# A change to a kernel

A Trainium2 kernel in raw Bass. Each change is traced through the code before it is run; then its result is given, and at the end why.

## The inputs

From the reference program:

~~~python
D_MODEL = 1024
BATCH = 1
SEQ = 1024
DEPTH = 2
CHUNK = 64
Q_BLOCK = 128
N_MIXERS = 2
BRANCH_WIDTH = D_MODEL
IN_WIDTH = 4 * BRANCH_WIDTH
SB_HEADS = 16
SB_HEAD_DIM = BRANCH_WIDTH // SB_HEADS
DIFF_HEADS = 8
DIFF_HEAD_DIM = BRANCH_WIDTH // (2 * DIFF_HEADS)
N_DIFF_LAYERS = DEPTH // N_MIXERS
ALIBI_MAX_EXP = 8.0
RMS_EPS = 1e-6
NEG_INF = -1e30
kernel_name = "hybrid_stickbreak_diffattn_adaln_trunk"
_drawn_inputs = setup_inputs
def setup_inputs(seed: int = 0) -> dict:
    key = jax.random.key(seed)
    ks = jax.random.split(key, 12)
    d = D_MODEL
    f = jnp.float32
    x = jax.random.normal(ks[0], (BATCH, SEQ, d), f)
    c = jax.random.normal(ks[1], (BATCH, d), f)
    w_ada = jax.random.normal(ks[2], (DEPTH, d, 3 * d), f) * (0.5 * d ** -0.5)
    b_ada = jax.random.normal(ks[3], (DEPTH, 3 * d), f) * 0.01
    g_pre = 1.0 + 0.1 * jax.random.normal(ks[4], (DEPTH, d), f)
    g_post = 1.0 + 0.1 * jax.random.normal(ks[5], (DEPTH, d), f)
    w_in = jax.random.normal(ks[6], (DEPTH, d, IN_WIDTH), f) * d ** -0.5
    w_out = jax.random.normal(ks[7], (DEPTH, BRANCH_WIDTH, d), f) * BRANCH_WIDTH ** -0.5
    diff_lambda = 0.1 * jax.random.normal(ks[8], (N_DIFF_LAYERS, 4, DIFF_HEAD_DIM), f)
    diff_subln = 1.0 + 0.1 * jax.random.normal(ks[9], (N_DIFF_LAYERS, 2 * DIFF_HEAD_DIM), f)
    return {"x": x, "c": c, "w_ada": w_ada, "b_ada": b_ada, "g_pre": g_pre, "g_post": g_post,
            "w_in": w_in, "w_out": w_out, "diff_lambda": diff_lambda, "diff_subln": diff_subln}
def setup_inputs(seed=0):
    import zlib
    import numpy as np
    out = dict(_drawn_inputs(seed))
    spreads = {}
    factors = {'b_ada': 3.234}
    for name, (base, spread) in spreads.items():
        noise = np.random.default_rng([zlib.crc32(name.encode()), seed]).standard_normal(out[name].shape)
        drawn = base * np.exp(spread * noise) if base else spread * noise
        out[name] = __import__('jax').numpy.asarray(drawn.astype(out[name].dtype))
    for name, factor in factors.items():
        out[name] = (out[name] * factor).astype(out[name].dtype)
    return out
~~~

## The kernel

This version passes the check below. Parts that the changes do not touch are left out, as marked.

~~~python
import math
import concourse.bass as bass
from concourse import mybir
F32 = mybir.dt.float32
F32R = mybir.dt.float32r
BF16 = mybir.dt.bfloat16
I32 = mybir.dt.int32
ALU = mybir.AluOpType
ACT = mybir.ActivationFunctionType
AX = mybir.AxisListType
P = 128
D = 1024
S = 1024
KT = D // P
NT = S // P
HALF = 512
PAIRS = D // P
HD = 64
GW = 2 * P
# ... lines 20 to 26 left out
AHEAD = NT // 2
MULS = 3
# ... lines 29 to 35 left out
def shares(total, weights):
    whole, acc, cut = sum(weights), 0, [0]
    for w in weights:
        acc += w
        cut.append(round(total * acc / whole))
    return list(zip(cut[:-1], cut[1:]))
# ... lines 42 to 51 left out
def trunk(nc, x, c, w_ada, b_ada, g_pre, g_post, w_in, w_out, diff_lambda, diff_subln, out):
    base = (nc.sbuf_base + 63) // 64 * 64
# ... lines 54 to 89 left out
    at = [204.125]
# ... lines 91 to 109 left out
    m["pm"] = [nc.alloc_psum_tensor(f"bank{i}", [P, HALF], F32) for i in range(8)]
# ... lines 111 to 120 left out
    outp = [OutProjection(nc, m, sb, 0, (6, 7, 4, 5, 2, 3, 0, 1), sems)]
    outp.append(OutProjection(nc, m, sb, 1, tuple(range(NT)), sems, outp[0]))
# ... lines 123 to 128 left out
class Prologue:
    PIECE = 4 * P
    OPS = KT + 1
    LOW = KT // 2
    LINKS = 3 * 2
    T = ((0, 1), (6, 7), (0, 1), (6, 7), (6, 7), (4, 1), (6, 7), (4, 1))
    WARM = (24, 12)
    ACC = ((3, 4), (0, 1), (6, 7))
    ROWS = ((0, KT), (KT, 3 * KT * DEPTH), (7 * KT, KT * DEPTH), (9 * KT, KT * DEPTH), (11 * KT, 1))
# ... lines 138 to 175 left out
    def units(self, phase):
        low, high = range(self.LOW), range(self.LOW, KT)
# ... lines 178 to 205 left out
    def gpsimd(self, pool):
# ... lines 207 to 216 left out
        nc.gpsimd.affine_select(out=m["mask_b"][:, :], in_=m["mask_b"][:, :], compare_op=ALU.is_gt, fill=NEG,
                                base=0, pattern=[[-1, P]], channel_multiplier=1).then_inc(self.consts, 1)
# ... lines 219 to 226 left out
    def scalar(self, act):
        nc, m, st = self.nc, self.m, self.m["stat"]
        inputs = self.inputs
        rows = (inputs["c"].rearrange("b (k p) -> (b k) p", p=P), inputs["b_ada"].rearrange("l (k p) -> (l k) p", p=P),
                inputs["g_pre"].rearrange("l (k p) -> (l k) p", p=P), inputs["g_post"].rearrange("l (k p) -> (l k) p", p=P),
                inputs["diff_subln"])
        for (at, n), source in zip(self.ROWS, rows):
# ... lines 234 to 257 left out
        def weights_hi(kind, signal):
            act.wait_ge(signal, 16)
            nc.scalar.activation(self.w_hi[kind][:, :, :], self.w_raw[kind][:, :, :],
                                 ACT.Copy).then_inc(self.proj.hi_done, 1)
# ... lines 262 to 302 left out
    def vector(self, dve):
# ... lines 304 to 346 left out
        def modulate(phase):
            units, first = self.units(phase)
# ... lines 349 to 365 left out
        rows = [self.vec_t[:, at:at + n] for at, n in self.ROWS]
# ... lines 367 to 400 left out
    def tensor(self, pe):
        nc, m = self.nc, self.m
        def turn(t):
# ... lines 404 to 407 left out
            for k in range(KT):
                mm = nc.tensor.transpose(m["pm"][self.T[t][k // 4]][:, k % 4 * P:(k % 4 + 1) * P],
                                         self.xt[t][:, k * P:(k + 1) * P], m["ident"][:, :])
            mm.then_inc(self.turned, 1)
# ... lines 412 to 414 left out
        def row(n, h):
            pe.wait_ge(self.ada_in[2 * n][h], 16)
            for k in range(h * self.LOW, (h + 1) * self.LOW):
                mm = nc.tensor.matmul(self.row[0:1, :], m["cond"][:, k:k + 1], self.ada_w[2 * n][:, k, :],
                                      start=(k == 0), stop=(k == KT - 1))
            if h:
                mm.then_inc(self.row_done, 1)
        def columns(i):
# ... lines 423 to 427 left out
            for j in range(self.LOW):
# ... lines 429 to 433 left out
                mm = nc.tensor.matmul(self.cols[:, at + j:at + j + 1], w, one, start=True, stop=True)
            mm.then_inc(self.cols_done, 1)
        def project(kinds, phase, picked):
            units, first = self.units(phase)
            for n in picked:
# ... lines 439 to 441 left out
                for kind in kinds:
                    if phase == 0 and n == 0:
                        pe.wait_ge(self.proj.lo_done, done(kind))
                    for part in range(MULS):
                        w = (self.w_hi, self.w_hi, self.w_lo)[part][kind]
                        h = (m["h_hi"], m["h_lo"], m["h_hi"])[part]
                        mm = nc.tensor.matmul(m["pm"][self.ACC[kind][half]][:, :], w[:, k, :],
                                              h[:, k, half * HALF:(half + 1) * HALF],
                                              start=(k == 0 and part == 0), stop=(k == KT - 1 and part == MULS - 1))
                    if k == KT - 1:
                        mm.then_inc(self.proj.group_done, 1)
# ... lines 453 to 485 left out
class Projection:
    def __init__(self, nc, m, w_in, tag):
        self.nc, self.m, self.w_in = nc, m, w_in
        self.bank = m["pm"][6:8]
# ... lines 490 to 527 left out
    def multiply(self, pe, pair, first, last, freed=None):
        m, nc = self.m, self.nc
        for n in range(first, last):
            group, i = divmod(n, GROUP)
            kind, half = divmod(group, 2)
            k, part = divmod(i, MULS)
            if freed and kind == 3:
                k, j = divmod(n - 2 * kind * GROUP, 2 * MULS)
                half, part = divmod(j, MULS)
# ... lines 537 to 548 left out
            mm = nc.tensor.matmul(self.bank[half][:, :], w[:, k, :], h[:, k, half * HALF:(half + 1) * HALF],
                                  start=(i == 0), stop=(i == GROUP - 1))
            if i == GROUP - 1:
                mm.then_inc(self.group_done, 1)
            elif freed and kind == 3 and half == 1 and part == MULS - 1 and k % 2:
                mm.then_inc(freed, 1)
    def keep(self, engine, pair, kind, half, pack, bank=None):
# ... lines 556 to 560 left out
        dst = (self.m["uq"], self.m["uk"], self.m["uv"])[kind][:, half * HALF:(half + 1) * HALF]
        bank = bank or self.bank[half]
        if engine is self.nc.vector:
            ins = self.nc.vector.tensor_copy(dst, bank[:, :])
        else:
            ins = self.nc.scalar.activation(dst, bank[:, :], ACT.Copy)
        ins.then_inc(self.u_done, 1)
class Packing:
# ... lines 569 to 573 left out
    def rows(self, h):
        return slice(HD * h, HD * h + HD), slice(HD - HD * h, 2 * HD - HD * h)
    def hi(self, act, n):
        own, other = self.rows(n % 2)
# ... lines 578 to 580 left out
    def key_lo(self, dve, pair, h):
        own, _ = self.rows(h)
# ... lines 583 to 586 left out
    def lo(self, dve, pair, n):
        h = n % 2
        own, other = self.rows(h)
# ... lines 590 to 601 left out
class HeadPacking(Packing):
    def hi(self, act, n):
        h, part = divmod(n, 3)
        own, other = self.rows(h)
        src = self.m["uk" if part else "uq"]
        dst = self.m["k_hi" if part else "q"][h]
        self.nc.scalar.activation(dst[other if part == 2 else own, :], src[own, :], ACT.Copy).then_inc(self.hi_done, 1)
    def lo(self, dve, pair, n):
        h, part = divmod(n, 2)
        own, other = self.rows(h)
        m, v = self.m, self.nc.vector
        dve.wait_ge(self.hi_done, done(6 * pair + 3 * h + part))
        if part == 0:
# ... lines 615 to 624 left out
class FirstPair:
    GROUPS = ((0, 1), (1, 1), (2, 1), (1, 0), (0, 0), (2, 0))
    BANKS = (0, 1, 4, 3, 2, 5)
    def __init__(self, nc, m, sb, proj, outp, sems, w_in):
        self.nc, self.m, self.proj, self.outp, self.sems, self.w_in = nc, m, proj, outp, sems, w_in
# ... lines 630 to 639 left out
    def cols(self, half):
        return slice(half * HALF, (half + 1) * HALF)
    def group(self, kind, half):
        return self.GROUPS.index((kind, half))
# ... lines 644 to 648 left out
    def weights_hi(self, act):
        self.proj.first_hi(act)
        act.wait_ge(self.v_loaded, 16)
        self.nc.scalar.activation(self.v_hi[:, :, :], self.v_raw[:, :, :], ACT.Copy).then_inc(self.proj.hi_done, 1)
# ... lines 653 to 658 left out
    def turned_in(self, engine, half, k):
        if k == 0:
            engine.wait_ge(self.outp.product, self.outp.products(NT - 1, 1 - half))
            engine.wait_ge(self.sems["left_kept"], NT if half == 0 else self.outp.SEQ.index(AHEAD - 1) + 1)
        if k in (0, KT // 2):
            engine.wait_ge(self.sems["right_kept"], NT if half == 0 else self.outp.SEQ.index(AHEAD - 1) + 1)
# ... lines 665 to 670 left out
    def lo(self, dve, half, k):
        m, v = self.m, self.nc.vector
        self.turned_in(dve, half, k)
        h32 = m["h32"][k % 2][:, 0:HALF]
# ... lines 675 to 680 left out
    def project(self, pe, half, kinds, ks):
        m = self.m
        for k in ks:
            pe.wait_ge(self.hi_done, self.unit(half, k))
            pe.wait_ge(self.lo_done, self.unit(half, k))
            for kind in kinds:
# ... lines 687 to 690 left out
                bank = m["pm"][self.BANKS[self.group(kind, half)]]
                for part, (w, h) in enumerate(((w_hi, "h_hi"), (w_hi, "h_lo"), (w_lo, "h_hi"))):
                    mm = self.nc.tensor.matmul(bank[:, :], w[:, k, :], m[h][:, k, self.cols(half)],
                                               start=(k == 0 and part == 0), stop=(k == KT - 1 and part == MULS - 1))
                if k == KT - 1:
                    mm.then_inc(self.proj.group_done, 1)
    def keep(self, act, kind, half):
        at = self.group(kind, half)
# ... lines 699 to 703 left out
    def pack_hi(self, act, half, n):
        own, other = self.pack.rows(n % 2)
# ... lines 706 to 710 left out
    def pack_lo(self, dve, half, n, keys):
        h, cols = n % 2, self.cols(half)
        own, other = self.pack.rows(h)
# ... lines 714 to 726 left out
    def distances(self):
        self.nc.gpsimd.iota(self.m["dist"][:, :], pattern=[[-1, S]], base=S - P,
# ... lines 729 to 740 left out
class OutProjection:
    SEQ = (0, 1, 2, 4, 3, 5, 6, 7)
    def __init__(self, nc, m, sb, layer, order, sems, before=None):
        self.nc, self.m, self.layer, self.order, self.sems = nc, m, layer, order, sems
        self.xt = [sb(f"o{layer}_x{s}", [P, D], F32, 128 + 4 * s) for s in range(2)]
        self.gate = sb(f"o{layer}_gate", [P, D], F32, 144)
        self.parked = [sb(f"o{layer}_parked{t}", [P, D], F32, 96 + 4 * t) for t in range(AHEAD)]
        self.y_hi = [sb(f"o{layer}_ahead_hi{s}", [P, KT, P], F32R, 112 + 8 * s) for s in range(2)]
# ... lines 749 to 754 stand in the diff
            self.hi_done, self.lo_done, self.product, self.kept = (before.hi_done, before.lo_done, before.product,
                                                                   before.kept)
            self.early_hi, self.early_lo = before.early_hi, before.early_lo
            self.early_product, self.early_kept = before.early_product, before.early_kept
            return
# ... lines 760 to 773 left out
    def load_gate(self, sp, gate_rows):
        sp.dma_start(self.gate[:, :], gate_rows[self.layer:self.layer + 1, :].broadcast_to([P, D])
# ... lines 776 to 782 left out
    def weights_hi(self, act, k):
        act.wait_ge(self.weights_in[k // 2], 16 * self.layer + 16)
        self.nc.scalar.activation(self.m["wo_hi"][:, k, :], self.m["wo_raw"][:, k, :],
                                  ACT.Copy).then_inc(self.weights_hi_done, 1)
    def weights_lo(self, engine, k):
        engine.wait_ge(self.weights_hi_done, KT * self.layer + k + 1)
        engine.tensor_tensor(self.m["wo_lo"][:, k, :], self.m["wo_raw"][:, k, :],
                             self.m["wo_hi"][:, k, :].bitcast(F32), ALU.subtract).then_inc(self.weights_lo_done, 1)
    def products(self, t, h):
        at = self.SECOND.index(t) if t < AHEAD else t
        return done(2 * (NT * self.layer + at) + h)
    def splits(self, t):
        return done(NT * self.layer + (self.SECOND.index(t) if t < AHEAD else t))
    HI, LO = 2 * (KT - 1), KT - 1
# ... lines 797 to 814 stand in the diff
        if t == 0:
            act.wait_ge(pack.lo_done, done(4 * PAIRS - 1))
        elif t >= 2:
            act.wait_ge(self.early_product, self.early(t - 2, 1))
        ks = slice(0, KT - 1)
        self.nc.scalar.activation(self.y_hi[t % 2][:, ks, :], self.m["y"][:, ks, self.tokens(t)],
                                  ACT.Copy).then_inc(self.early_hi, 1)
    def early_split_lo(self, dve, t, pack):
        if t == 0:
            dve.wait_ge(pack.hi_done, done(6 * PAIRS - 1))
        dve.wait_ge(self.early_hi, AHEAD * self.layer + t + 1)
# ... lines 826 to 829 left out
    def late_bank(self, t):
        return self.m["pm"][0:2] if self.layer and t % 2 else self.bank
# ... lines 832 to 835 left out
    def split_hi(self, act, t):
        if t < AHEAD:
# ... lines 838 to 846 left out
    def split_lo(self, dve, t):
        dve.wait_ge(self.hi_done, self.splits(t))
        y = self.m["y"]
        if t < AHEAD:
            ins = self.nc.vector.tensor_tensor(self.last_row_lo(t), y[:, KT - 1, self.tokens(t)],
                                               self.last_row_hi(t).bitcast(F32), ALU.subtract)
        else:
            ins = self.nc.vector.tensor_tensor(self.y_lo[t % 2][:, :, :], y[:, :, self.tokens(t)],
                                               self.y_hi[t % 2][:, :, :].bitcast(F32), ALU.subtract)
# ... lines 856 to 871 stand in the diff
                        pe.wait_ge(proj.sz_done, done(2 * (PAIRS - 1) + h))
                    else:
# ... lines 874 to 885 stand in the diff
                    if at == 0:
                        pe.wait_ge(self.early_kept, self.early(AHEAD - 1, h))
                    elif at == 1 and scores_read:
                        pe.wait_ge(*scores_read)
                    else:
                        pe.wait_ge(self.kept, 2 * (AHEAD * self.layer + at - (2 if scores_read else 1)) + h + 1)
                signal = self.product
            if k == KT - 1:
                y = self.last_row_lo(t) if part == 2 else self.last_row_hi(t)
            else:
# ... lines 896 to 904 stand in the diff
        self.nc.scalar.activation(self.parked[t][:, h * HALF:(h + 1) * HALF], self.bank[h][:, :],
                                  ACT.Copy).then_inc(self.early_kept, 1)
    def keep(self, dve, t, h):
        dve.wait_ge(self.product, self.products(t, h))
        dve.wait_ge(self.early_kept, self.early(t, h))
# ... lines 910 to 924 stand in the diff
    def __init__(self, groups):
        self.groups = groups
        self.tiles = [(h, 2 * gg + j) for h, gg in groups for j in range(2)]
        self.ch = [len(widths(i)) for _, i in self.tiles]
        self.at = [sum(self.ch[:t]) for t in range(len(self.tiles))]
        self.chunks = sum(self.ch)
    def first(self, h):
        return [head for head, _ in self.tiles].index(h)
def stick_breaking(nc, m, pro, proj, outp, w_out, w_ada, x, gate_rows):
# ... lines 934 to 944 left out
    L, T, O = m["pm"][0:3], m["pm"][3:5], m["pm"][5]
    assert NCH % 3 == 0 and NB % 2 == 0 and LAST.chunks == NCH
# ... lines 947 to 955 left out
    def groups(p, s, first):
        g, odd = divmod(s - LAG - 2, 2)
# ... lines 958 to 960 left out
    def attention(s):
# ... lines 962 to 965 left out
        if (s - LAG) % 2 == 0:
            ns += 236 * (2 * LOOP.groups[(s - LAG - 2) // 2 % GROUPS][1] + 2)
# ... lines 968 to 971 left out
    WORK = shares(8 * GROUP, [max(0.0, STEP - c) for c in COST])
    END = [next(s for s in range(TILES) if WORK[s][1] >= (g + 1) * GROUP) for g in range(8)]
    Z_AT = [[half for half in range(2) if END[half] == s] for s in range(TILES)] + [[]] * (STEPS - TILES)
    U_AT = [[divmod(g, 2) for g in range(6) if END[2 + g] == s] for s in range(TILES)]
# ... lines 976 to 978 left out
    ADA_AT = {s: k for k, s in enumerate((5, 7, 8, 9, 11, 12, 13, 15))}
    ADA_GROUP = 6
    LAST_Z = shares(2 * GROUP, [1] * 3 + [0] * (STEPS - 3))
    LAST_Z_AT = [[0, 1] if s == 2 else [] for s in range(STEPS)]
    LAST_ADA_AT = {s: k for k, s in enumerate(range(3, 11))}
# ... lines 984 to 986 left out
    OUT_HI_AT = {2: (0, 1), 3: (2, 3, 4, 5), 4: (6, 7)}
    OUT_LO_AT = {5 + k // 2: (k, k + 1) for k in range(0, KT, 2)}
    EARLY_AT = {4: 0, 5: 1, 7: 2, 9: 3}
    MULTIPLY = shares(outp.EARLY, [0] * 5 + [2, 2, 2, 2, 3, 3, 3, 3])
    MULTIPLY += [(f + outp.EARLY, l + outp.EARLY) for f, l in shares(outp.ALL - outp.EARLY, [6, 6, 8, 8, 8, 8, 8])]
    assert len(MULTIPLY) == STEPS
    EARLY_KEPT, KEPT = outp.ended(MULTIPLY, False), outp.ended(MULTIPLY, True)
    AHEAD_AT = [{12: (2, 3), 14: (0,), 16: (1,), 18: (AHEAD,)}.get(s, ()) for s in range(STEPS)]
# ... lines 995 to 1017 left out
    def ada_columns(p):
        return 2 * KT if of(p) is LAST else 3 * KT + HALF // P * (p - 1)
# ... lines 1020 to 1022 left out
    with nc.Block() as block:
        @block.sync
        def _(sp):
# ... lines 1026 to 1029 left out
            def ada(p, *ks):
                layer, at = (1, (p - 1) * HALF) if not isinstance(p, int) else (0, 2 * D + (0 if p else HALF))
                for k in ks:
                    sp.wait_ge(ada_summed, done(KT * p + k - 1))
                    sp.dma_start(m["ada_slice"][:, :], w_ada[layer, k * P:(k + 1) * P, bass.ds(at, HALF)]
# ... lines 1035 to 1059 left out
        def _(pe):
            for q in (outp.product, proj.group_done, logits, turned, o_done, ada_done):
                pe.sem_inc(q, CREDIT)
            def score(p, t):
# ... lines 1064 to 1067 left out
                for n, (k0, w) in enumerate(widths(i)):
                    ch = of(p).at[t] + n
                    bank = L[ch % 3]
                    pe.wait_ge(gates, done(NCH * p + ch - 3))
                    diag = k0 + w == P * (i + 1)
                    nc.tensor.matmul(bank[:, 0:w], qs, m["k_hi"][h][:, k0:k0 + w], start=True, stop=False)
                    mm = nc.tensor.matmul(bank[:, 0:w], qs, m["k_lo"][h][:, k0:k0 + w], start=False, stop=not diag)
                    if diag:
                        mm = nc.tensor.matmul(bank[:, w - P:w], m["ident_b"][:, :], m["mask_b"][:, :],
                                              start=False, stop=True)
                    mm.then_inc(logits, 1)
            def turn(p, t):
# ... lines 1080 to 1082 left out
                for n, (k0, w) in enumerate(widths(i)):
                    b = batch(p, t) + n
                    pe.wait_ge(lo_done, done(NB * p + b - 2))
                    for j in range(w // P):
                        at = S - P * (i + 1) + k0 + j * P
                        mm = nc.tensor.transpose(T[b % 2][:, j * P:(j + 1) * P], a[:, at:at + P], m["ident"][:, :])
                    mm.then_inc(turned, 1)
            def values(p, g):
                h, gg = of(p).groups[g]
                pe.wait_ge(lo_done, done(last_batch(p, 2 * g + 1)))
                pe.wait_ge(y_done, done(GROUPS * p + g - 1))
                if g == ada_group(p):
                    pe.wait_ge(ada_summed, done(KT * p + KT - 1))
                    for j in range(HALF // P):
                        mm = nc.tensor.matmul(O[:, GW + j:GW + j + 1], m["ada_acc"][:, j * P:(j + 1) * P],
                                              m["ones"][:, 0:1], start=True, stop=True)
                    mm.then_inc(ada_done, 1)
                tiles = 2 * gg + 2
                for j in range(tiles):
                    c0 = P if j == tiles - 1 else 0
                    for w in (m["wt_hi"], m["wt_lo"]):
                        mm = nc.tensor.matmul(O[:, c0:GW], m["v"][h][:, j, :], w[:, j, c0:GW],
                                              start=(j == 0 and w is m["wt_hi"]),
                                              stop=(j == tiles - 1 and w is m["wt_lo"]))
                mm.then_inc(o_done, 1)
            def turn_values(p):
                for b in range(2):
                    pe.wait_ge(proj.u_done, done(6 * p + 4 + b))
                    pe.wait_ge(lo_done, done(value_batch(p, b) - 2))
                    for j in range(4):
                        at = (4 * b + j) * P
                        mm = nc.tensor.transpose(value_bank(p, b)[:, j * P:(j + 1) * P], m["uv"][:, at:at + P],
                                                 m["ident"][:, :])
                    mm.then_inc(turned, 1)
            def share(p, s, project, part):
                def cut(f, l):
                    c = f + (l - f) // (4 if s == VALUES else 2)
                    return ((f, c), (c, l))[part]
                if not project:
                    f, l = cut(*LAST_Z[s])
                    proj.multiply(pe, p, 6 * GROUP + f, 6 * GROUP + l, freed=z_freed)
                    if MULTIPLY[s][0] == 0:
# ... lines 1125 to 1163 left out
        def _(act):
# ... lines 1165 to 1178 left out
            def weights_hi(p, t):
                i = of(p).tiles[t][1]
                for n, (k0, w) in enumerate(widths(i)):
                    b = batch(p, t) + n
                    act.wait_ge(turned, done(NB * p + b))
                    if n == 0:
                        act.wait_ge(o_done, done(GROUPS * p + t // 2 - 1))
                    c0 = (t % 2) * P
                    dst = m["wt_hi"][:, k0 // P:(k0 + w) // P, c0:c0 + P]
                    nc.scalar.activation(dst, T[b % 2][:, 0:w].rearrange("p (j q) -> p j q", q=P),
                                         ACT.Copy).then_inc(hi_done, 1)
# ... lines 1190 to 1195 left out
            def z_gate(p, half):
                y = m["y"][:, :, :].rearrange("r k t -> r (k t)")
                act.wait_ge(proj.group_done, done(8 * p + 6 + half))
                nc.scalar.activation(y[:, bass.ds(p * S + half * HALF, HALF)], proj.bank[half][:, :],
                                     ACT.Sigmoid).then_inc(zsig, 1)
# ... lines 1201 to 1220 left out
            def pair(p, first, project):
                for s in range(TILES if project else STEPS):
                    for t in () if project else AHEAD_AT[s]:
                        act.wait_ge(y_done, done(GROUPS * p + LAST.groups.index((1, outp.order[t] // 2))))
# ... lines 1225 to 1227 left out
                    if s in EARLY_AT and not project:
                        if EARLY_AT[s] == 0:
                            act.wait_ge(y_done, done(GROUPS * p - 1))
                        outp.early_split_hi(act, EARLY_AT[s], pack)
                    if s == VALUES:
                        values_hi(p)
                    for q, g in groups(p, s, first):
                        other_part(q, g)
                    for q, t in tiles(p, s, first):
                        weights_hi(q, t)
                    for half in (Z_AT if project else LAST_Z_AT)[s]:
                        z_gate(p, half)
                    for kind, half in U_AT[s] if project else ():
                        keep_u(p + 1, kind, half)
                    for n in () if first else HI_OWN.get(s, ()):
# ... lines 1243 to 1249 left out
                    for k in () if project else OUT_HI_AT.get(s, ()):
                        outp.weights_hi(act, k)
# ... lines 1252 to 1265 left out
        def _(dve):
# ... lines 1267 to 1276 left out
            def weights_lo(p, t):
                i = of(p).tiles[t][1]
                for n, (k0, w) in enumerate(widths(i)):
# ... lines 1280 to 1287 left out
            def add_parts(p, g):
                h, gg = of(p).groups[g]
                own = slice(HD * h, HD * h + HD)
                dve.wait_ge(part_done, done(GROUPS * p + g))
                if g == ada_group(p):
                    n = HALF // P
# ... lines 1294 to 1300 left out
            def z_gate(p, half):
                y = m["y"][:, :, :].rearrange("r k t -> r (k t)")
                dve.wait_ge(zsig, done(2 * p + half))
                sz = y[:, bass.ds(p * S + half * HALF, HALF)]
                nc.vector.tensor_tensor(sz, proj.bank[half][:, :], sz, ALU.mult).then_inc(proj.sz_done, 1)
# ... lines 1306 to 1316 left out
            def finish_ada():
# ... lines 1318 to 1329 left out
                for layer in range(DEPTH):
                    cols = slice((3 * layer + 2) * KT, (3 * layer + 3) * KT)
                    link(tt(m["gate_col"][:, layer * KT:(layer + 1) * KT], ada[:, cols], g[:, layer, KT:2 * KT],
# ... lines 1333 to 1346 left out
            def pair(p, first, project):
                for s in range(TILES if project else STEPS):
# ... lines 1349 to 1352 left out
                    for q, g in groups(p, s, first):
# ... lines 1354 to 1358 left out
                    for half in (Z_AT if project else LAST_Z_AT)[s]:
                        z_gate(p, half)
                    lo_own = LO_OWN if project else LAST_LO_AT
                    if not first and s in lo_own:
                        pack.lo(dve, p, lo_own[s])
                    if project and s in LO_NEXT:
                        pack.lo(dve, p + 1, LO_NEXT[s])
# ... lines 1366 to 1370 left out
                    for k in () if project else OUT_LO_AT.get(s, ()):
                        outp.weights_lo(dve, k)
                    if s in EARLY_AT and not project:
                        outp.early_split_lo(dve, EARLY_AT[s], pack)
# ... lines 1375 to 1380 left out
            for n in range(4):
                pack.lo(dve, 0, n)
# ... lines 1383 to 1387 left out
        def _(pool):
# ... lines 1389 to 1408 left out
def differential(nc, m, pro, proj, outp, w_out, first, source, gate_rows):
# ... lines 1410 to 1417 left out
    L, T, O = m["pm"][0:3], m["pm"][3:5], m["pm"][5]
    RA = 3
    assert NCH % 3 == 0 and NB % 2 == 0
    def ring(t):
        return t % RA
    EARLY = 2
    Z = shares(2 * GROUP, [1] * EARLY + [0] * (STEPS - EARLY))
    QK = shares(4 * GROUP, [0] * EARLY + [14] + [4 + t for t in range(EARLY + 1, NT)] + [0] * (STEPS - NT))
# ... lines 1426 to 1435 stand in the diff
    AHEAD_AT = [{9: (2, 3, 0), 10: (1, AHEAD)}.get(s, ()) for s in range(STEPS)]
    def sem(name):
        return nc.alloc_semaphore("d_" + name)
    logits, biased, negmax, expd = sem("logits"), sem("biased"), sem("negmax"), sem("expd")
    inverse, inverse_lam, weighted = sem("inverse"), sem("inverse_lam"), sem("weighted")
    turned, hi_done, lo_done = sem("turned"), sem("hi_done"), sem("lo_done")
# ... lines 1442 to 1448 left out
        at = {"max": 0, "neg": 4, "sum": 6, "inv": 8, "lam": 10}[name]
# ... lines 1450 to 1455 left out
    with nc.Block() as block:
        @block.sync
        def _(sp):
# ... lines 1459 to 1467 left out
        def _(pe):
            for q in (logits, turned, o_done, sum_done):
                pe.sem_inc(q, CREDIT)
            def score(p, t, n):
# ... lines 1472 to 1474 left out
                for c, (k0, w) in enumerate(widths(t)):
                    ch = CAT[t] + n * BCH[t] + c
                    bank = L[ch % 3]
                    pe.wait_ge(biased, done(NCH * p + ch - 3))
                    nc.tensor.matmul(bank[:, 0:w], qs, m["k_hi"][n][:, k0:k0 + w], start=True, stop=False)
                    nc.tensor.matmul(bank[:, 0:w], qs, m["k_lo"][n][:, k0:k0 + w], start=False,
                                     stop=True).then_inc(logits, 1)
            def turn(p, t):
                pe.wait_ge(weighted, done(NT * p + t))
                a = m["a"][ring(t)]
                for n, (k0, w) in enumerate(widths(t)):
                    b = 2 + BAT[t] + n
                    pe.wait_ge(lo_done, done(NB * p + b - 2))
                    for j in range(w // P):
                        at = S - P * (t + 1) + k0 + j * P
                        mm = nc.tensor.transpose(T[b % 2][:, j * P:(j + 1) * P], a[:, at:at + P], m["ident"][:, :])
                    mm.then_inc(turned, 1)
            def values(p, g):
# ... lines 1493 to 1495 left out
                for j in range(tiles):
                    c0 = P if j == tiles - 1 else 0
                    for i, (v, w) in enumerate(((0, "wt_hi"), (0, "wt_lo"), (1, "wt_hi"))):
                        mm = nc.tensor.matmul(O[:, c0:GW], m["v"][v][:, j, :], m[w][:, j, c0:GW],
                                              start=(j == 0 and i == 0), stop=(j == tiles - 1 and i == MULS - 1))
                mm.then_inc(o_done, 1)
# ... lines 1502 to 1506 left out
            def turn_values(p):
                for b in range(2):
                    pe.wait_ge(proj.u_done, done(6 * p + 5))
                    pe.wait_ge(lo_done, done(NB * p + b - 2))
                    for j in range(4):
                        at = (4 * b + j) * P
                        mm = nc.tensor.transpose(T[b][:, j * P:(j + 1) * P], m["uv"][:, at:at + P], m["ident"][:, :])
                    mm.then_inc(turned, 1)
# ... lines 1515 to 1520 left out
            def pair(p, project):
                for s in range(STEPS):
# ... lines 1523 to 1527 left out
                    if not project:
                        outp.multiply(pe, *(halves(*MULTIPLY[s])[0] if MULTIPLY[s][0] else (0, 0)), proj,
# ... lines 1530 to 1537 left out
                    if not project:
                        outp.multiply(pe, *(halves(*MULTIPLY[s])[1] if MULTIPLY[s][0] else MULTIPLY[s]), proj,
# ... lines 1540 to 1548 left out
        def _(act):
# ... lines 1550 to 1569 left out
            def weights_hi(p, t):
                for n, (k0, w) in enumerate(widths(t)):
                    b = 2 + BAT[t] + n
                    act.wait_ge(turned, done(NB * p + b))
                    if n == 0:
                        act.wait_ge(o_done, done(NG * p + t // 2 - 1))
                    c0 = (t % 2) * P
                    dst = m["wt_hi"][:, k0 // P:(k0 + w) // P, c0:c0 + P]
                    nc.scalar.activation(dst, T[b % 2][:, 0:w].rearrange("p (j q) -> p j q", q=P),
                                         ACT.Copy).then_inc(hi_done, 1)
# ... lines 1580 to 1596 left out
            def z_gate(p):
                y = m["y"][:, :, :].rearrange("r k t -> r (k t)")[:, bass.ds(p * S, S)]
                act.wait_ge(proj.sz_done, done(2 * p + 1))
                act.wait_ge(y_done, done(NG * p - 1))
                nc.scalar.activation(m["z_sig"][:, :], y, ACT.Sigmoid).then_inc(zsig, 1)
                act.preload_act_table_set("natural_log_exp_and_others")
# ... lines 1603 to 1614 left out
            def pair(p, project):
                for s in range(STEPS):
                    if s in EARLY_AT and not project:
                        if EARLY_AT[s] == 0:
                            act.wait_ge(y_done, done(NG * p - 1))
                        outp.early_split_hi(act, EARLY_AT[s], pack)
# ... lines 1621 to 1629 left out
                    if project:
                        for kind in SPLIT_AT[s]:
                            proj.split_hi(act, p + 1, kind)
                    if s == 1:
                        values_hi(p)
                    if s >= 4 and s % 2 == 0:
# ... lines 1636 to 1652 stand in the diff
            act.wait_ge(pro.lam_sum, 2)
            nc.scalar.activation(m["lam"][:, 6:8], m["lam"][:, 4:6], ACT.Exp).then_inc(pro.lam_exp, 1)
            first.keep(act, 0, 0)
            for n in range(2):
                first.pack_hi(act, 0, n)
            first.keep(act, 2, 0)
# ... lines 1659 to 1662 left out
        def _(dve):
# ... lines 1664 to 1677 left out
            def add_bias(p, t):
                if t == 0:
                    dve.wait_ge(halved, done(p - 1))
                for n in range(MAPS):
# ... lines 1682 to 1684 left out
                    for c, (k0, w) in enumerate(widths(t)):
# ... lines 1686 to 1716 left out
            def weights_lo(p, t):
                for n, (k0, w) in enumerate(widths(t)):
# ... lines 1719 to 1726 left out
            def keep_z(p, half):
                y = m["y"][:, :, :].rearrange("r k t -> r (k t)")[:, bass.ds(p * S + half * HALF, HALF)]
                dve.wait_ge(proj.group_done, done(8 * p + 6 + half))
                nc.vector.tensor_copy(y, proj.bank[half][:, :]).then_inc(proj.sz_done, 1)
            def z_gate(p):
                y = m["y"][:, :, :].rearrange("r k t -> r (k t)")[:, bass.ds(p * S, S)]
                dve.wait_ge(zsig, done(p))
                nc.vector.scalar_tensor_tensor(out=y, in0=y, scalar=m["lam"][:, 3:4], in1=m["z_sig"][:, :],
                                               op0=ALU.mult, op1=ALU.mult).then_inc(z_gated, 1)
# ... lines 1736 to 1742 left out
            def pair(p, project):
                for s in range(STEPS):
# ... lines 1745 to 1749 left out
                        add_bias(p, s)
                    if 1 <= s <= NT:
                        combine(p, s - 1)
                    if s in EARLY_AT and not project:
                        outp.early_split_lo(dve, EARLY_AT[s], pack)
                    for half in (Z_AT if project else LAST_Z_AT)[s]:
# ... lines 1756 to 1765 stand in the diff
                                pack.lo(dve, p + 1, n)
                    for k in () if project else OUT_LO_AT.get(s, ()):
                        outp.weights_lo(dve, k)
                    for t, h in () if project else KEPT[s]:
                        outp.keep(dve, t, h)
# ... lines 1771 to 1776 left out
        def _(pool):
# ... lines 1778 to 1800 left out
def project_out(nc, m, sb, sems, layer, outp, source, target, first):
    FRESH = NT - AHEAD
    SEQ = outp.SEQ
    y_hi = [outp.y_hi[0], sb(f"o{layer}_y_hi", [P, KT, P], F32R, 120)]
    y_lo = [outp.y_lo[0], sb(f"o{layer}_y_lo", [P, KT, P], F32R, 124)]
    xt, gate = outp.xt, outp.gate
    res = [sb(f"o{layer}_res{s}", [P, D], F32, 136 + 4 * s) for s in range(2)]
    xn = [sb(f"o{layer}_xn{s}", [P, D], F32, 148 + 4 * s) for s in range(2)]
    st = m["stat"]
    bank = m["pm"][0:4]
    T = [m["pm"][4:6], m["pm"][6:8]]
# ... lines 1812 to 1816 left out
    BEFORE = NT * layer
    LOADS = 16 * (NT // 2) * layer
# ... lines 1819 to 1824 left out
    def half_cols(i):
        return slice((1 - i) * HALF, (2 - i) * HALF)
    def raw(n, i):
        t = SEQ[n]
        if t < AHEAD:
            return outp.parked[t][:, half_cols(i)]
        return bank[2 * ((t - AHEAD) % 2) + 1 - i][:, :]
    def rows(n):
        return outp.tokens(SEQ[n])
    with nc.Block() as block:
        @block.sync
        def _(sp):
            if first:
                first.load_values(sp)
            for n in range(NT):
                sp.wait_ge(added, BEFORE + n + 1)
                sp.dma_start(target[rows(n), :], res[n % 2][:, :]).then_inc(stored[n % 2], 16)
                if n + 2 < NT:
                    sp.dma_start(xt[n % 2][:, :], source[rows(n + 2), :]).then_inc(loaded[n % 2], 16)
                if n == AHEAD and first:
# ... lines 1845 to 1850 left out
        def _(act):
            def split(j):
                t = AHEAD + j
# ... lines 1854 to 1857 left out
            def square(n, i):
                if SEQ[n] >= AHEAD:
# ... lines 1860 to 1883 left out
            def keep_left(n):
                act.wait_ge(turned, n + 1)
                t4 = T[n % 2][0][:, :].rearrange("p (k t) -> p k t", t=P)
                nc.scalar.activation(m["y"][:, 0:4, rows(n)], t4, ACT.Copy).then_inc(left_kept, 1)
# ... lines 1888 to 1915 left out
            first.weights_hi(act)
# ... lines 1917 to 1946 left out
        def _(dve):
            def split(j):
                t = AHEAD + j
# ... lines 1950 to 1977 left out
            def keep_right(n):
                dve.wait_ge(turned, n + 1)
                t4 = T[n % 2][1][:, :].rearrange("p (k t) -> p k t", t=P)
                nc.vector.tensor_copy(m["y"][:, 4:8, rows(n)], t4).then_inc(right_kept, 1)
            split(1)
            dve.wait_ge(gate_in, 16 * layer + 16)
# ... lines 1984 to 2033 left out
        def _(pe):
            def multiply(j, i):
                if i == 0:
                    pe.wait_ge(lo_done, outp.splits(AHEAD + j))
                if j >= 2:
                    pe.wait_ge(scaled, 2 * (BEFORE + SEQ.index(AHEAD + j - 2)) + i + 1)
                for k in range(KT):
                    for part, (y, w) in enumerate(((y_hi, "wo_hi"), (y_hi, "wo_lo"), (y_lo, "wo_hi"))):
                        mm = nc.tensor.matmul(bank[2 * (j % 2) + 1 - i][:, :], y[j % 2][:, k, :],
                                              m[w][:, k, half_cols(i)],
                                              start=(k == 0 and part == 0), stop=(k == KT - 1 and part == MULS - 1))
                mm.then_inc(product, 1)
            def turn(n):
# ... lines 2047 to 2050 left out
                for k in range(KT):
                    mm = nc.tensor.transpose(T[n % 2][k // 4][:, k % 4 * P:(k % 4 + 1) * P],
                                             xn[n % 2][:, k * P:(k + 1) * P], m["ident"][:, :])
                mm.then_inc(turned, 1)
# ... lines 2055 to 2076 left out
        def _(pool):
# ... lines 2078 to 2096 left out
~~~

## The check

Each version is built for the chip and then run in the instruction-level simulator with its race detector on. The run must end, and the outputs must be finite and agree with the reference within bounds. A version can fail by a data race, a semaphore race, a deadlock, NaN or inf, wrong values, a read of memory that it has not written, or a refusal by the build. The simulator fills memory that was never written with NaN and refuses most reads of bytes that still belong to an earlier tile.

## Change 1, to the kernel above

~~~diff
--- before.py
+++ after.py
@@ -749,6 +749,13 @@
         self.y_lo = [sb(f"o{layer}_ahead_lo{s}", [P, KT, P], F32R, 116 - 8 * s) for s in range(2)]
         self.bank = m["pm"][6:8]
         self.low_end = sb(f"o{layer}_low_end", [P, P], F32R, 148)
+        self.units = list(self.early_units())
+        assert len(self.units) == self.EARLY
+        self.units += self.late_units()
+        assert len(self.units) == self.ALL
+        groups = [(n >= self.EARLY, t, h) for n, (t, h, _, _) in enumerate(self.units)]
+        self.begins = {groups.index(g) for g in set(groups)}
+        self.ends = {len(groups) - 1 - groups[::-1].index(g) for g in set(groups)}
         if before:
             self.gate_stored, self.weights_in = before.gate_stored, before.weights_in
             self.weights_hi_done, self.weights_lo_done = before.weights_hi_done, before.weights_lo_done
@@ -797,18 +804,23 @@
     EARLY = 2 * (2 * HI + 2 * (HI + LO))
     ALL = EARLY + 2 * (2 * MULS + 2 * (LO + MULS))
     SECOND = (2, 3, 0, 1)
-    def early_at(self, n):
-        if n < 4 * self.HI:
-            return n // (2 * self.HI), n % (2 * self.HI), self.HI
-        n -= 4 * self.HI
-        size = self.HI + self.LO
-        return 2 + n // (2 * size), n % (2 * size), size
-    def late_at(self, n):
-        if n < 4 * MULS:
-            return self.SECOND[n // (2 * MULS)], n % (2 * MULS), MULS
-        n -= 4 * MULS
-        size = self.LO + MULS
-        return self.SECOND[2 + n // (2 * size)], n % (2 * size), size
+    def early_units(self):
+        rows = range(KT - 1)
+        for t in range(AHEAD):
+            high = [(t, h, k, part) for h in range(2) for k in rows for part in (0, 2)]
+            low = [(t, h, k, 1) for h in range(2) for k in rows] if t >= 2 else []
+            if self.layer == 0:
+                yield from sorted(high + low, key=lambda u: (u[1], u[3] == 1))
+            elif t == 0:
+                yield from sorted(high, key=lambda u: (u[2], u[1]))
+            else:
+                yield from high + low
+    def late_units(self):
+        for t in self.SECOND:
+            for h in range(2):
+                if t < 2:
+                    yield from ((t, h, k, 1) for k in range(KT - 1))
+                yield from ((t, h, KT - 1, part) for part in range(MULS))
     def early(self, t, h):
         return 2 * (AHEAD * self.layer + t) + h + 1
     def early_split_hi(self, act, t, pack):
@@ -856,16 +868,14 @@
         ins.then_inc(self.lo_done, 1)
     def multiply(self, pe, first, last, proj, scores_read=None):
         for n in range(first, last):
+            t, h, k, part = self.units[n]
+            begins, ends = n in self.begins, n in self.ends
             if n < self.EARLY:
-                t, i, size = self.early_at(n)
-                h, i = divmod(i, size)
-                lo = i >= self.HI
-                k, part = (i - self.HI, 1) if lo else (i // 2, (0, 2)[i % 2])
-                if n < self.HI and part == 0:
+                if t == 0 and h == 0 and part == 0:
                     pe.wait_ge(self.weights_hi_done, KT * self.layer + k + 1)
-                if lo and t == 2 and h == 0 and k == 0:
+                if t == 2 and h == 0 and k == 0 and part == 1:
                     pe.wait_ge(self.weights_lo_done, KT * self.layer + KT)
-                if i == 0:
+                if begins:
                     if h == 0:
                         pe.wait_ge(self.early_lo, AHEAD * self.layer + t + 1)
                     if t == 0:
@@ -874,12 +884,9 @@
                         pe.wait_ge(self.early_kept, self.early(t - 1, h))
                 signal = self.early_product
             else:
-                t, i, size = self.late_at(n - self.EARLY)
-                h, i = divmod(i, size)
-                k, part = (i, 1) if i < size - MULS else (KT - 1, i - (size - MULS))
                 if n == self.EARLY:
                     pe.wait_ge(self.weights_hi_done, KT * self.layer + KT)
-                if i == 0:
+                if begins:
                     if h == 0:
                         pe.wait_ge(self.lo_done, self.splits(t))
                     at = self.SECOND.index(t)
@@ -896,9 +903,8 @@
                 y = (self.y_lo if part == 2 else self.y_hi)[t % 2][:, k, :]
             w = self.m[("wo_hi", "wo_lo", "wo_hi")[part]]
             bank = self.late_bank(t)[h] if n >= self.EARLY else self.bank[h]
-            mm = self.nc.tensor.matmul(bank[:, :], y, w[:, k, h * HALF:(h + 1) * HALF], start=(i == 0),
-                                       stop=(i == size - 1))
-            if i == size - 1:
+            mm = self.nc.tensor.matmul(bank[:, :], y, w[:, k, h * HALF:(h + 1) * HALF], start=begins, stop=ends)
+            if ends:
                 mm.then_inc(signal, 1)
     def early_keep(self, act, t, h):
         act.wait_ge(self.early_product, self.early(t, h if t < AHEAD - 1 else 1))
@@ -910,15 +916,8 @@
         parked = self.parked[t][:, h * HALF:(h + 1) * HALF]
         self.nc.vector.tensor_tensor(parked, self.late_bank(t)[h][:, :], parked, ALU.add).then_inc(self.kept, 1)
     def ended(self, multiplies, late):
-        base, at = (self.EARLY, self.late_at) if late else (0, self.early_at)
-        found = []
-        for f, l in multiplies:
-            found.append([])
-            for n in range(max(f, base), l if late else min(l, self.EARLY)):
-                t, i, size = at(n - base)
-                if i % size == size - 1:
-                    found[-1].append((t, i // size))
-        return found
+        return [[self.units[n][:2] for n in range(f, l) if n in self.ends and (n >= self.EARLY) == late]
+                for f, l in multiplies]
 def halves(f, l):
     return (f, (f + l) // 2), ((f + l) // 2, l)
 class Order:
@@ -1426,10 +1425,10 @@
     V = shares(2 * GROUP, [0] * NT + [1] * (STEPS - NT))
     Z_AT, U_AT, SPLIT_AT = schedule(Z, QK, V, (2, 1, 1))
     LAST_Z_AT = [[0, 1] if s == EARLY - 1 else [] for s in range(STEPS)]
-    OUT_HI_AT = {1: (0, 1), 2: (2, 3, 4, 5), 3: (6, 7)}
-    OUT_LO_AT = {2 + k // 2: (k, k + 1) for k in range(0, KT, 2)}
-    EARLY_AT = {4: 0, 5: 1, 6: 2, 7: 3}
-    MULTIPLY = shares(outp.EARLY, [0] * 4 + [14, 28, 28, 42, 28])
+    OUT_HI_AT = {1: (0, 1), 2: (2, 3, 4, 5, 6, 7)}
+    OUT_LO_AT = {3: (0, 1), 4: (2, 3, 4), 5: (5, 6, 7)}
+    EARLY_AT = {1: 0, 2: 1, 3: 2, 6: 3}
+    MULTIPLY = shares(outp.EARLY, [0] * 2 + [28, 28, 14, 14, 14, 28, 14])
     MULTIPLY += [(f + outp.EARLY, l + outp.EARLY) for f, l in shares(outp.ALL - outp.EARLY, [24, 28])]
     assert len(MULTIPLY) == STEPS
     EARLY_KEPT, KEPT = outp.ended(MULTIPLY, False), outp.ended(MULTIPLY, True)
@@ -1636,17 +1635,17 @@
                         keep_output(p, s // 2 - 2)
                     if LAG <= s < NT + LAG:
                         weights_hi(p, s - LAG)
-                    if s == EARLY:
+                    if s == (EARLY if project else EARLY + 1):
                         z_gate(p)
                     if s >= NT and project:
                         for n in ((0, 1, 2, 3), (4, 5), ())[s - NT]:
                             pack_hi(p + 1, n)
                     for kind, half in U_AT[s] if project else ():
                         keep_u(p + 1, kind, half)
+                    for k in () if project else OUT_HI_AT.get(s, ()):
+                        outp.weights_hi(act, k)
                     for t, h in () if project else EARLY_KEPT[s]:
                         outp.early_keep(act, t, h)
-                    for k in () if project else OUT_HI_AT.get(s, ()):
-                        outp.weights_hi(act, k)
                 inverse_root(p, NG - 1)
             proj.split_hi(act, 0, 3)
             act.preload_act_table_set("natural_log_exp_and_others")
@@ -1756,10 +1755,12 @@
                         keep_z(p, half)
                     if s == 1:
                         values_lo(p)
-                    if s == EARLY + 1:
+                    if s == EARLY + 1 and project:
                         z_gate(p)
                     if LAG <= s < NT + LAG:
                         weights_lo(p, s - LAG)
+                    if s == EARLY + 1 and not project:
+                        z_gate(p)
                     if project:
                         if s >= NT:
                             for n in ((0, 1), (2, 3), ())[s - NT]:
~~~

### Trace

1. Hunks in order.
- `OutProjection.__init__` gains `units`, `begins` and `ends`, built before `if before:`; it adds no buffer.
- `early_at`/`late_at` give way to `early_units`/`late_units`. Layer 1 now interleaves the halves of t=0 (banks 6 and 7) and puts every high product of t=2, 3 before the low ones.
- `multiply` reads the unit list and takes start/stop and the waits from `begins`/`ends`.
- `ended` uses the same lists.
- In `differential`, `OUT_HI_AT`, `OUT_LO_AT`, `EARLY_AT` and `MULTIPLY` move. This touches wo_hi, wo_lo, y_hi, y_lo, parked and semaphores weights_hi_done, weights_lo_done, early_hi, early_lo, early_product, early_kept.
- ACT: `z_gate` goes to step 3 for the last pair, and `weights_hi` goes before `early_keep`.
- DVE: `z_gate` goes after `weights_lo` for the last pair.

2. Do the asserts hold? HI = 14, LO = 7, so EARLY = 2*(28+42) = 140. The generator yields 28+28+42+42 = 140. Late units are 2*(2*3) for t=2,3 plus 2*(2*(7+3)) for t=0,1, or 52, and ALL = 140+2*(6+20) = 192. The counts match. `layer` is set on the first line of `__init__`, and the early return for layer 1 comes after the lists are built.

3. Is layer 0 unchanged? The sort key is `(h, part == 1)`, and the sort is stable. Each half has 14 high units with parts 0, 2 alternating, then, for t=2 and t=3 only, 7 low units. That is the old sequence, and late order is likewise the old one.

4. Layer 1, t=0. Sorting by (k, h) gives n=0,1: h0 k0 parts 0,2; n=2,3: h1 k0; n=4: h0 k1; the last are n=24,25 for h0 and n=26,27 for h1. `begins` holds 0 and 2, `ends` holds 25 and 27. Two accumulation groups are open together: does one start clear the other? `self.bank[h]` is `pm[6:8][h]`, two banks. The Trainium skill's PSUM page limits the clear of `first_mm` to the one bank of its output, so neither group loses its bits.

5. t=2 runs h0 high 56..69, h1 high 70..83, h0 low 84..90, h1 low 91..97. t=3 runs 98..111, 112..125, 126..132, 133..139. Starts are at 56, 70, 98, 112 and stops at 90, 97, 132, 139. Does `early(t, h) = 2*(4*layer+t)+h+1` still name the right increment? Every t ends h0 and then h1, and matmuls complete in program order, so the count holds.

6. Waits in `multiply`. `t == 0 and h == 0 and part == 0` waits for weight k before either half uses it, since h0 precedes h1 at each k. The low weights are waited for at n=84, the first part-1 unit. Each `begins` waits sz_done (t=0) or `early_kept(t-1, h)`, so no bank is restarted before it has been read. h1 has no early_lo wait of its own, but h0 took it earlier on the same queue.

7. Schedule. `MULTIPLY` is now (0,0), (0,0), (0,28), (28,56), (56,70), (70,84), (84,98), (98,126), (126,140), then the two late shares, 11 entries as before. `EARLY_KEPT` is step 2: (0,0),(0,1); step 3: (1,0),(1,1); step 6: (2,0),(2,1); step 8: (3,0),(3,1).

8. Deadlock at step 2? PE needs weights 2..7, which ACT now issues at the end of step 2, after `weights_hi(p, s - LAG)`, which waits for `turned`. If PE multiplied before its transposes, both would stall. But `if MULTIPLY[s][0] else (0, 0)` empties the first portion, because `MULTIPLY[2][0]` is 0; the whole range runs at the second place, after the middle lines of the step. Those lines are left out, but the guard puts all 28 units as late as the step allows. ACT then issues weights 2..7 before `early_keep(0,0)`. The swapped order is needed, since `early_keep` first would wait for a product that needs those weights. It is right.

9. Step 3: ACT `early_split_hi(2)` waits `early(0,1)`, ended in PE step 2. PE n=28 needs early_lo for t=1 (DVE step 2) and kept (0,0) (ACT step 2). Step 4: n=56 needs early_lo for t=2 (DVE step 3) and kept (1,0) (ACT step 3). Step 5: n=70 needs kept (1,1), present. Step 6: n=84 needs eight low weights, and DVE issues 2+3+3 in steps 3, 4 and 5. `early_split_hi(3)` waits `early(1,1)`, ended in step 3. Step 7: n=98 needs early_lo for t=3 (DVE step 6) and kept (2,0) (ACT step 6). No wait points forward.

10. Slot reuse. y_hi[0] of t=2 overwrites t=0 only after `early(0,1)`; the low half follows through early_hi. y_lo[1] sits at 116-8 = 108 KiB and parked[3] at 96+12 = 108 KiB, the same bytes. `early_keep` for t=3 waits for h=1 even when storing h=0, so unit 139 has ended. ACT at step 8 waits with PE able to run: n=112 needs kept (2,1) only.

11. z path. DVE `keep_z` at step 1 gives sz_done, ACT `z_gate` at step 3 gives zsig, DVE `z_gate` in step 3 consumes it. DVE `weights_lo` now comes first and waits for ACT `weights_hi` of the same step, which ACT issues before its `z_gate`. The old DVE order would also run. Early splits read `ks = slice(0, KT - 1)`, rows 0..6, while the z gate writes row 7, so they do not touch. The first `keep_output` comes at step 4, after the gate.

12. Earlier use of memory: `early_split_hi(0)` at step 1 instead of 4 writes 112..116 KiB before `values_hi(p)` of that step, while PE may still transpose uv and multiply by the last z weights. ACT has waited for `y_done` of pair 6 and for `pack.lo_done`; DVE waits `pack.hi_done`. Nothing printed there orders it after the uv transposes or z products. Whether uv, z_sig or kind 3's weights share 96..124 KiB is in left-out lines. parked[0] at 96 is likewise written from step 2. This stays open.

13. Does `y_done` of pair 6 come by step 1? The producing lines are left out. ACT issues `inverse_root(p, NG - 1)` at the end of a pair, so the last group looks closed near the boundary.

14. Late stage: n=140 at step 9 waits `early_kept` (3,h), stored in ACT step 8; `scores_read` and `late_bank` are unchanged. `ended` with late filters by `n >= EARLY` and gives (t, h) in stop order.

15. Weighing: the printed lines give a consistent order of groups, counts and waits, and the deadlock at step 2 is avoided. The riskiest new access is the step 1 write of y_hi[0], closed only in part by `act.wait_ge(pack.lo_done, done(4*PAIRS-1))`; if its bytes are shared, a data race would be met first. A pass is forecast.

Verdict before the run: it passes the check (chance of passing: 75 in 100).

### Result

The version passed the check.

## Why change 1 passed

A near version deadlocked:

~~~text
DeadlockException: Deadlock detected!
simulate(): machine quiescent with 52 timeline(s) still parked — deadlock:
  core 0 I-6024: parked on SemWait { wait: SyncWait { sync_type: semaphore, id: 228, ant_name: Some("d_logits"), wait_mode: sem_ge_imm, wait_value: Some(224), wait_reg: None }, receive_overhead_ns: 0 }
  core 0 I-6757: parked on SemWait { wait: SyncWait { sync_type: semaphore, id: 183, ant_name: Some("o_w_hi_done"), wait_mode: sem_ge_imm, wait_value: Some(11), wait_reg: None }, receive_overhead_ns: 29 }
~~~

From that version to this one:

~~~diff
--- before.py
+++ after.py
@@ -1427,6 +1427,6 @@
     LAST_Z_AT = [[0, 1] if s == EARLY - 1 else [] for s in range(STEPS)]
     OUT_HI_AT = {1: (0, 1), 2: (2, 3, 4, 5, 6, 7)}
-    OUT_LO_AT = {3: (0,), 4: (1, 2), 5: (3, 4), 6: (5, 6, 7)}
-    EARLY_AT = {1: 0, 2: 1, 4: 2, 6: 3}
+    OUT_LO_AT = {3: (0, 1), 4: (2, 3, 4), 5: (5, 6, 7)}
+    EARLY_AT = {1: 0, 2: 1, 3: 2, 6: 3}
     MULTIPLY = shares(outp.EARLY, [0] * 2 + [28, 28, 14, 14, 14, 28, 14])
     MULTIPLY += [(f + outp.EARLY, l + outp.EARLY) for f, l in shares(outp.ALL - outp.EARLY, [24, 28])]
@@ -1643,8 +1643,8 @@
                     for kind, half in U_AT[s] if project else ():
                         keep_u(p + 1, kind, half)
+                    for k in () if project else OUT_HI_AT.get(s, ()):
+                        outp.weights_hi(act, k)
                     for t, h in () if project else EARLY_KEPT[s]:
                         outp.early_keep(act, t, h)
-                    for k in () if project else OUT_HI_AT.get(s, ()):
-                        outp.weights_hi(act, k)
                 inverse_root(p, NG - 1)
             proj.split_hi(act, 0, 3)
~~~

The easiest place to break is step 2 of the last `differential` pair. There PE runs units 0 to 27, all of t=0. `MULTIPLY[2][0]` is 0, so they run at the second `outp.multiply` of the step. At each k, `pe.wait_ge(self.weights_hi_done, KT * self.layer + k + 1)` asks for one more high weight, and the products end only at units 25 and 27, with k=6. ACT has issued only weights 0 and 1 at step 1.

The near version ran `early_keep` for (0,0) and (0,1) before `outp.weights_hi(act, k)` for k=2 to 7. ACT then waited for a product that PE could finish only with weights 2 to 6 of these. Its message has a wait on `o_w_hi_done` for 11 = 8 + 2 + 1: layer 1, k=2. The message names no engine; it is likely PE at its first k=2 unit. The parked `d_logits` wait is likely SP's, for scores that PE never reached.

This version puts the `OUT_HI_AT` loop before the `EARLY_KEPT` loop, so all eight weights are issued before ACT waits for the product. The deciding rule comes from the code: a wait must not stand ahead, on its engine's in-order queue, of the instruction that it indirectly needs. The message fits the cycle.

On a chip. No chip run of this version is shown, and a pass in the simulator leaves that open.

The trace in hindsight. The forecast was right. Step 8 decided it and found the very cycle of the near run. Step 6 is false in "Each `begins` waits sz_done (t=0) or early_kept(t-1, h)": that holds for the early units, while late ones wait for `early_kept` of t=3, `scores_read` or `self.kept`; step 14 partly repairs this. Step 8 is also off in "PE needs weights 2..7": units 0 to 27 stop at k=6, so they need weights 2 to 6, and PE's first `weights_hi_done` wait for weight 7 is at n=140; the cycle is the same. Step 8's place for the transposes, step 11's claim that the old DVE order would also run, and step 13 rest on left-out lines or a guess; the old order is not run. The pass settles, for the simulator, step 12's doubt about the earlier write of `y_hi[0]` and step 13's about `y_done`.

To carry over. When products are moved to an earlier pipeline step, check that each engine issues the operand writes they need ahead of its own wait for those products within that step.
